# A change to a kernel

A Trainium2 kernel in raw Bass. Each change is traced through the code before it is run; then its result is given, and at the end why.

## The inputs

From the reference program:

~~~python
D_MODEL = 1024
BATCH = 1
SEQ = 512
DEPTH = 2
N_SUB = 3
HALF_STEP = 0.5
D_FF = 2816
CONV_WIDTH = 4
EPS = 1e-6
LRU_WIDTH = D_MODEL
LRU_HEADS = 8
LRU_BLOCK = LRU_WIDTH // LRU_HEADS
LRU_C = 8.0
SSD_WIDTH = D_MODEL
SSD_HEADDIM = 64
SSD_HEADS = SSD_WIDTH // SSD_HEADDIM
SSD_GROUPS = 2
SSD_STATE = 128
SSD_CHUNK = 128
SSD_CONV_DIM = SSD_WIDTH + 2 * SSD_GROUPS * SSD_STATE
HYB_SPLITS = (LRU_WIDTH, 2 * LRU_WIDTH, 2 * LRU_WIDTH + SSD_WIDTH, 2 * LRU_WIDTH + SSD_WIDTH + SSD_CONV_DIM)
HYB_IN = HYB_SPLITS[-1] + SSD_HEADS
HYB_OUT = LRU_WIDTH + SSD_WIDTH
MLSTM_WIDTH = 2 * D_MODEL
MLSTM_HEADS = 4
MLSTM_HEADDIM = MLSTM_WIDTH // MLSTM_HEADS
MLSTM_QKV_BLOCK = 4
MLSTM_CHUNK = 64
N_EVEN = (DEPTH + 1) // 2
N_ODD = DEPTH // 2
DEPTH_2 = 1
HEAD_DIM = 64
ATTN_GROUPS = ((128, 1), (512, 4), (2048, 16))
ATTN_HEADS_PER_GROUP = 4
ATTN_HEADS = ATTN_HEADS_PER_GROUP * len(ATTN_GROUPS)
ATTN_WIDTH = ATTN_HEADS * HEAD_DIM
ATTN_BLOCK = 128
ROPE_THETA = 500000.0
def setup_inputs(seed=0):
    out = dict(first_inputs(seed))
    for name, value in second_inputs(seed + 1).items():
        if name != "x":
            out[name + "_2"] = value
    return out
def setup_inputs(seed=0):
    import zlib
    import numpy as np
    out = dict(_drawn_inputs(seed))
    spreads = {}
    factors = {'lru_ba': 8.0,
     'lru_bx': 8.0,
     'ssd_conv_b': 2.992,
     'ssd_d': 3.202,
     'mlstm_conv_b': 3.139,
     'mlstm_norm_g': 2.741,
     'mlstm_skip': 4.074,
     'norm_mix_post_2': 3.839,
     'norm_ffn_pre_2': 3.513,
     'norm_ffn_post_2': 4.148,
     'iclr_a0_2': 5.989,
     'gn_w_2': 4.386,
     'gn_b_2': 8.0}
    for name, (base, spread) in spreads.items():
        noise = np.random.default_rng([zlib.crc32(name.encode()), seed]).standard_normal(out[name].shape)
        drawn = base * np.exp(spread * noise) if base else spread * noise
        out[name] = __import__('jax').numpy.asarray(drawn.astype(out[name].dtype))
    for name, factor in factors.items():
        out[name] = (out[name] * factor).astype(out[name].dtype)
    return out
~~~

## The kernel

This version passes the check below. Parts that the changes do not touch are left out, as marked.

~~~python
from contextlib import ExitStack, contextmanager
import numpy as np
import concourse.bass as bass
from concourse import mybir
F32 = mybir.dt.float32
F32R = mybir.dt.float32r
I32 = mybir.dt.int32
ALU = mybir.AluOpType
ACT = mybir.ActivationFunctionType
AX_X = mybir.AxisListType.X
P = 128
S = 512
# ... lines 13 to 26 left out
SSD_H, SSD_P, SSD_G = 16, 64, 2
SSD_PAIRS = SSD_H // SSD_G // 2
# ... lines 29 to 156 left out
def rolled(eng, n, body):
    if n > 2:
        with eng.Fori(0, n - 1) as i:
            body(i, False)
    elif n == 2:
        body(0, False)
    body(n - 1, True)
def gemm(K, w, kb, n_tiles, nxt, mm, pe_wait, act_evac=None, dve_evac=None, turn=4, post=None, side=None, head=None, squares=None, fetched=RING, fetch=RING):
# ... lines 165 to 168 left out
    with nc.Block() as block:
        @block.sync
        def _(sp):
# ... lines 172 to 184 left out
            rolled(sp, n, body)
        @block.scalar
        def _(act):
# ... lines 188 to 198 left out
            rolled(act, n, body)
        @block.vector
        def _(dve):
# ... lines 202 to 214 left out
            rolled(dve, n, body)
        @block.tensor
        def _(pe):
# ... lines 218 to 236 left out
            rolled(pe, n, body)
            if post:
                post(pe)
        if squares:
            @block.gpsimd
            def _(pool):
# ... lines 243 to 246 left out
                rolled(pool, DC // squares.per, body)
# ... lines 248 to 698 left out
def lru(K, proj, XB, GATE, wax, wax_loaded, dt_raw, dt_mm):
# ... lines 700 to 717 left out
    with nc.Block() as block:
        @block.sync
        def _(sp):
            with sp.Fori(0, DC // 2 - 1) as i:
# ... lines 722 to 725 left out
        def _(pe):
# ... lines 727 to 735 left out
            with pe.Fori(1, DC // 2) as i:
# ... lines 737 to 739 left out
        def _(act):
# ... lines 741 to 755 left out
            with act.Fori(1, DC // 2) as i:
# ... lines 757 to 760 left out
            with act.Fori(0, DC) as c:
                nc.scalar.activation(m2[:, bass.ds(c, 1), :], r_all[:, bass.ds(c, 1), :], ACT.Tanh, scale=lam[:, 3, bass.ds(c, 1)]).then_inc(a_done, 1)
            with act.Fori(0, DC) as c:
# ... lines 764 to 769 left out
        def _(dve):
# ... lines 771 to 781 left out
            with dve.Fori(0, DC // 2) as i:
# ... lines 783 to 788 left out
            with dve.Fori(0, DC) as c:
# ... lines 790 to 807 left out
def ssd(K, proj, XB, Z, B, dt):
# ... lines 809 to 821 left out
    arg, eb = [sb(f"arg{g}", [P, 2, S], 2 * g) for g in range(SSD_G)], [sb(f"eb{g}", [P, 2, S], 1) for g in range(SSD_G)]
# ... lines 823 to 832 left out
    N = {n: [K.sem(f"ssd_{n}{g}") for g in range(SSD_G)] for n in (
        "rows", "bc", "arg", "eb", "decay", "m", "cd", "xs", "xt", "xdt", "st_mm", "state", "y_mm", "y", "z")}
# ... lines 835 to 859 left out
            dve.wait_ge(wexp_done, 1)
            v.tensor_tensor(wst[:], wst[:], dt[:], ALU.mult).then_inc(wdone, 1)
            dve.wait_ge(tr_done, 1)
            v.tensor_copy(toks[:], K.ps[0][:, 0:3 * NT * H16].rearrange("p (k c h) -> p k c h", k=3, c=NT))
            dve.wait_ge(cb_done, 1)
            for g in range(SSD_G):
                v.tensor_copy(b_tok[:, g, :], K.ps[1 + g][:])
                v.tensor_tensor(cbm[:, g, :].rearrange("p (c l) -> p c l", c=NT), K.ps[3 + g][:].rearrange("p (c l) -> p c l", c=NT),
                                K.causal[:, None, :].to_broadcast([P, NT, P]), ALU.mult).then_inc(N["y"][g], 1)
        @block.tensor
        def _(pe):
            for g in range(SSD_G):
                bt, ct = proj[:, XB + DC + g, :], proj[:, XB + DC + SSD_G + g, :]
                for c in range(NT):
                    nc.tensor.transpose(K.ps[1 + g][:, c * P:(c + 1) * P], tile(bt, c), K.ident)
                    last = nc.tensor.matmul(K.ps[3 + g][:, c * P:(c + 1) * P], tile(bt, c), tile(ct, c), start=True, stop=True)
            last.then_inc(cb_done, 1)
            pe.wait_ge(wdone, 2)
            for k, t in enumerate((acs, dt, wst)):
                for c in range(NT):
                    last = nc.tensor.transpose(K.ps[0][:, (k * NT + c) * H16:(k * NT + c + 1) * H16], tile(t, c), K.ident[0:H16, 0:H16])
            last.then_inc(tr_done, 1)
            nc.tensor.matmul(K.ps[5][:, 0:NT * H16], K.ones[0:H16, :], diag[:], start=True, stop=True).then_inc(cb_done, 1)
    dcol = K.cols_at["ssd_d"][0]
    toks_v = toks[:]
    CD = [proj[:, XB + DC + SSD_G + g, :] for g in range(SSD_G)]
    BC, XT, ST, Y = (0, 1), 2, 2, 3
    ps = [[K.ps[4 * g + n] for n in range(4)] for g in range(SSD_G)]
    STATES = 1 + 2 * (NT - 2)
    groups = range(SSD_G)
    with nc.Block() as block:
        @block.gpsimd
        def _(pool):
            with pool.Fori(0, SSD_PAIRS) as i:
                for g in groups:
                    pool.wait_ge(N["y"][g], i + 1)
                    nc.gpsimd.tensor_copy(xs[g][:, None, :], proj[:, bass.ds(XB + g * SSD_PAIRS + i, 1), :]).then_inc(N["xs"][g], 1)
        @block.tensor
        def _(pe):
            with pe.Fori(0, SSD_PAIRS) as i:
                for g in groups:
                    pe.wait_ge(N["rows"][g], 2 * i + 2)
                    for hd in range(2):
                        last = nc.tensor.matmul(ps[g][BC[hd]][:], K.ones[0:H16, :], rows[g][:, hd, :], start=True, stop=True)
                    last.then_inc(N["bc"][g], 1)
                for g in groups:
                    pe.wait_ge(N["xs"][g], i + 1)
                    for c in range(NT):
                        last = nc.tensor.transpose(tile(ps[g][XT], c), tile(xs[g], c), K.ident)
                    last.then_inc(N["xt"][g], 1)
                for g in groups:
                    pe.wait_ge(N["xdt"][g], 2 * i + 2)
                    for c in range(NT - 1):
                        last = nc.tensor.matmul(tile(ps[g][ST], c), tile(b_tok[:, g, :], c), xw[g][:, c, :], start=True, stop=True)
                    last.then_inc(N["st_mm"][g], 1)
                for g in groups:
                    pe.wait_ge(N["m"][g], i + 1)
                    pe.wait_ge(N["cd"][g], i + 1)
                    pe.wait_ge(N["state"][g], STATES * i + STATES)
                    for hd in range(2):
                        lo, hi = hd * SSD_P, (hd + 1) * SSD_P
                        for c in range(NT):
                            dst = ps[g][Y][lo:hi, c * P:(c + 1) * P]
                            last = nc.tensor.matmul(dst, xdt[g][:, c, lo:hi], tile(arg[g][:, hd, :], c), start=True, stop=c == 0)
                            if c:
                                last = nc.tensor.matmul(dst, state[g][:, c - 1, lo:hi], tile(eb[g][:, hd, :], c), start=False, stop=True)
                    last.then_inc(N["y_mm"][g], 1)
        @block.scalar
        def _(act):
            with act.Fori(0, SSD_PAIRS) as i:
                for g in groups:
                    act.wait_ge(N["bc"][g], i + 1)
                    act.wait_ge(N["y"][g], i + 1)
                    for hd in range(2):
                        nc.scalar.activation(eb[g][:, hd, :], ps[g][BC[hd]][:], ACT.Exp).then_inc(N["eb"][g], 1)
                for g in groups:
                    act.wait_ge(N["arg"][g], 2 * NT * i + 2 * NT)
                    nc.scalar.activation(arg[g][:], arg[g][:], ACT.Exp).then_inc(N["decay"][g], 1)
        @block.vector
        def _(dve):
# ... lines 940 to 952 stand in the diff
                for g in groups:
                    dve.wait_ge(N["xt"][g], i + 1)
                    for k, t in ((1, xdt[g]), (2, xw[g])):
                        v.tensor_tensor(t[:].rearrange("p c (h w) -> p c h w", h=2), ps[g][XT][:].rearrange("p (c h w) -> p c h w", c=NT, h=2),
                                        toks_v[:, k, :, bass.ds(heads(g, i), 2)][:, :, :, None].to_broadcast([P, NT, 2, SSD_P]), ALU.mult).then_inc(N["xdt"][g], 1)
                for g in groups:
                    dve.wait_ge(N["st_mm"][g], i + 1)
                    v.tensor_copy(state[g][:, 0, :], ps[g][ST][:, 0:P]).then_inc(N["state"][g], 1)
                    for c in range(1, NT - 1):
                        dve.wait_ge(N["state"][g], STATES * i + 1 + 2 * (c - 1))
                        for hd in range(2):
                            lo, hi = hd * SSD_P, (hd + 1) * SSD_P
                            v.scalar_tensor_tensor(state[g][:, c, lo:hi], state[g][:, c - 1, lo:hi], edec[:, c, bass.ds(heads(g, i) + hd, 1)],
                                                   ps[g][ST][:, c * P + lo:c * P + hi], ALU.mult, ALU.add).then_inc(N["state"][g], 1)
# ... lines 967 to 972 stand in the diff
                    v.scalar_tensor_tensor(y, xs[g][:], K.cols[:, bass.ds(dcol + g * SSD_PAIRS + i, 1)], ps[g][Y][:], ALU.mult, ALU.add).then_inc(N["z"][g], 1)
# ... lines 974 to 979 stand in the diff
    hi = K.at("hyb_hi", [P, n, S], F32R, K.h_at)
    lo = K.at("hyb_lo", [P, n, S], F32R, K.arena)
    B = K.arena + HYB * S * 4
    sq = K.at("hyb_sq", [P, DC, S], F32, B)
    rstd = K.at("hyb_rstd", [P, SSD_G, S], F32, B + DC * S * 4)
    sq_done, sum_done, r_done, root_done, v_done, hi_done = (K.sem(f"hyb_{k}") for k in ("sq", "sum", "r", "root", "v", "hi"))
    per = DC // SSD_G
    ng = K.cols_at["ssd_norm_g"][0]
    with nc.Block() as block:
        @block.scalar
        def _(act):
            for g in range(SSD_G):
                nc.scalar.activation(sq[:, per * g:per * (g + 1), :], proj[:, GATE + DC + per * g:GATE + DC + per * (g + 1), :], ACT.Square).then_inc(sq_done, 1)
            with act.Fori(0, DC) as c:
                nc.scalar.activation(hi[:, bass.ds(c, 1), :], proj[:, bass.ds(GATE + c, 1), :], ACT.Copy).then_inc(hi_done, 1)
            for g in range(SSD_G):
                act.wait_ge(r_done, 2 * g + 2)
                nc.scalar.activation(rstd[:, g, :], rstd[:, g, :], ACT.Sqrt).then_inc(root_done, 1)
            with act.Fori(0, DC) as c:
                act.wait_ge(v_done, c + 1)
                nc.scalar.activation(hi[:, bass.ds(DC + c, 1), :], proj[:, bass.ds(GATE + DC + c, 1), :], ACT.Copy).then_inc(hi_done, 1)
        def low(eng, c):
            eng.tensor_tensor(lo[:, bass.ds(c, 1), :], proj[:, bass.ds(GATE + c, 1), :], hi[:, bass.ds(c, 1), :].bitcast(F32), ALU.subtract)
        @block.gpsimd
        def _(pool):
            with pool.Fori(0, DC) as c:
                pool.wait_ge(hi_done, c + 1)
                low(nc.gpsimd, c)
        @block.tensor
        def _(pe):
            for g in range(SSD_G):
                pe.wait_ge(sq_done, g + 1)
                for c in range(per):
                    last = nc.tensor.matmul(K.ps[g][:], K.ones, sq[:, per * g + c, :], start=c == 0, stop=c == per - 1)
                last.then_inc(sum_done, 1)
        @block.vector
        def _(dve):
            v = nc.vector
            for g in range(SSD_G):
                dve.wait_ge(sum_done, g + 1)
                v.tensor_scalar(rstd[:, g, :], K.ps[g][:], 1.0 / (per * P), EPS, ALU.mult, ALU.add).then_inc(r_done, 1)
                dve.wait_ge(r_done, 2 * g + 1)
                v.reciprocal(rstd[:, g, :], rstd[:, g, :]).then_inc(r_done, 1)
            for g in range(SSD_G):
                dve.wait_ge(root_done, g + 1)
                with dve.Fori(per * g, per * (g + 1)) as c:
                    y = proj[:, bass.ds(GATE + DC + c, 1), :]
                    v.scalar_tensor_tensor(y, y, K.cols[:, bass.ds(ng + c, 1)], rstd[:, g:g + 1, :], ALU.mult, ALU.mult).then_inc(v_done, 1)
            with dve.Fori(DC, 2 * DC) as c:
                dve.wait_ge(hi_done, c + 1)
                low(v, c)
    def mm(k, j):
        kc = (j % 2) * DC + k
        return hi[:, kc, :], lo[:, kc, :], j // 2, kc == 0, kc == n - 1
    project(K, K.dram["w_hout"], DC, 2, mm, nxt, lambda o: K.coef[:, bass.ds(o, 1)], Squares(K, "hyb", K.arena + n * S * 4))
def mlstm(K, nxt, head):
    nc, d = K.nc, K.dram
    A = K.arena
    PAD = S + CONV - 1
    xm = K.at("ml_xm", [P, MLC, PAD], F32, A)
    xc = K.at("ml_xc", [P, MLC, S], F32, A + MLC * PAD * 4)
    B = A + MLC * (PAD + S) * 4
    at = [B]
    def sb(name, shape):
        t = K.at("ml_" + name, shape, F32, at[0])
        at[0] += (int(np.prod(shape[1:])) * 4 + 31) // 32 * 32
        return t
    r_row, m_row = sb("r_row", [ML_H, S]), sb("m_row", [ML_H, S])
    ccol = sb("ccol", [P, NT, ML_H])
    sel = sb("sel", [P, S])
    bd = sb("bd", [P, HC, 3 * P])
    mix = at[0]
    q, k, v, e = (sb(n, [P, HC, S]) for n in "qkve")
    pad_done = K.sem("ml_pad_zeroed")
    with nc.Block() as block:
        @block.vector
        def _(dve):
            nc.vector.memset(xm[:, :, 0:CONV - 1], 0.0).then_inc(pad_done, 1)
    ae, de = conv_evacs(K, xm, xc, 0, 0, "ml_conv_w", "ml_conv_b", MLC, ring=False)
    stream_out(K, d["w_xm"], MLC, (d["w_z"], DC), ae, de, head=head, fetch=ML_FETCH)
# ... lines 1060 to 1084 left out
def ml_gates(K, xm, xc, r_row, m_row, ccol, base):
# ... lines 1086 to 1095 left out
    through = K.at("mlg_through", [P, MLC * 4 * ML_F], F32, K.w_raw_at + ML_FETCH * SLOT_BYTES)
# ... lines 1097 to 1103 left out
    with nc.Block() as block:
        @block.sync
        def _(sp):
# ... lines 1107 to 1111 left out
            with sp.Fori(0, parts // 2 - 1) as i:
# ... lines 1113 to 1124 left out
        def _(pe):
# ... lines 1126 to 1137 left out
            with pe.Fori(1, parts // 2) as i:
# ... lines 1139 to 1151 left out
        def _(dve):
            v = nc.vector
            link = Chain(dve, order)
            with dve.Fori(0, parts // 2) as i:
# ... lines 1156 to 1178 left out
def ml_heads(K, xm, xc, r_row, m_row, ccol, sel, bd, q, k, v, e):
    nc, d = K.nc, K.dram
    names = ("bd_free", "xs", "q_mm", "k_mm", "q", "k", "v_mm", "v", "sel", "bc", "arg", "e", "s_mm", "s", "den_mm", "rec", "num_mm", "h",
             "mean_mm", "hc", "sq", "var_mm", "r", "root", "mu", "normed")
    N = {n: K.count("mlh_" + n) for n in names}
# ... lines 1184 to 1190 left out
    with nc.Block() as block:
        @block.sync
        def _(sp):
# ... lines 1194 to 1196 left out
            with sp.Fori(0, ML_H - 1) as h:
# ... lines 1198 to 1200 left out
        def _(pool):
            with pool.Fori(0, ML_H) as h:
# ... lines 1203 to 1205 left out
        def _(pe):
            mmul = nc.tensor.matmul
            with pe.Fori(0, ML_H) as h:
# ... lines 1209 to 1225 left out
                mmul(K.ps[4][:], K.ones[rows, :], sel[rows, :], start=True, stop=True).then_inc(N["bc"].sem, 1)
# ... lines 1227 to 1232 left out
                mmul(K.ps[5][:], K.ones[rows, :], sel[rows, :], start=True, stop=True).then_inc(N["bc"].sem, 1)
# ... lines 1234 to 1250 left out
        def _(act):
            with act.Fori(0, ML_H) as h:
# ... lines 1253 to 1267 left out
        def _(dve):
            vv = nc.vector
            with dve.Fori(0, ML_H) as h:
# ... lines 1271 to 1275 left out
                dve.wait_ge(N["bc"].sem, 2 * h + 1)
# ... lines 1277 to 1292 left out
                dve.wait_ge(N["bc"].sem, 2 * h + 2)
# ... lines 1294 to 1459 left out
def attention(K, p1, o_hi, o_lo, base):
# ... lines 1461 to 1513 left out
    N = {n: K.count("ath_" + n) for n in names}
    for g in range(GROUPS):
# ... lines 1516 to 1522 left out
        with nc.Block() as block:
            @block.gpsimd
            def _(pool):
                with pool.Fori(0, 2) as i:
# ... lines 1527 to 1529 left out
            def _(pe):
                with pe.Fori(0, 2) as i:
# ... lines 1532 to 1559 left out
            def _(act):
                with act.Fori(0, 2) as i:
# ... lines 1562 to 1571 left out
            def _(dve):
# ... lines 1573 to 1575 left out
                with dve.Fori(0, 2) as i:
# ... lines 1577 to 1626 left out
    order2, ln_done, tr_done, e_done, bc_done, fin, hi_done = (K.count("atw_order"), *(K.sem("atw_" + n) for n in ("ln", "tr", "e", "bc", "fin", "hi")))
# ... lines 1628 to 1681 left out
def rwkv(K, lora, rkv, base):
# ... lines 1683 to 1692 left out
    kc, bc, ac, rc, bonus = ([sb(name, [P, S]), K.at(f"rw_{name}1", [P, S], F32, raw + n * S * 4)] for n, name in enumerate(names))
# ... lines 1694 to 1723 left out
    N = {n: K.count("rw_" + n) for n in PER}
# ... lines 1725 to 1752 left out
    def turns(eng, turn):
        turn(0, 0, False, True)
        with eng.Fori(0, DC // 2 - 1) as i:
# ... lines 1756 to 1762 left out
    with nc.Block() as block:
        @block.sync
        def _(sp):
# ... lines 1766 to 1770 left out
            with sp.Fori(0, DC - 2) as i:
# ... lines 1772 to 1796 left out
        def _(pe):
# ... lines 1798 to 1827 left out
            def turn(i, x, finish, prepare):
# ... lines 1829 to 1860 left out
                for n, (src, name, k) in enumerate(((vs, "vs", 1), (ac[x], "dec", 3), (kc[x], "dec", 4), (bc[x], "dec", 5))):
# ... lines 1862 to 1871 left out
                for hd in range(2):
                    if hd == 1:
                        after(pe, i, "tok", 4)
                    scores(hd, 0, bc[x], ac[x])
                    scores(hd, 1, ac[x], bc[x])
# ... lines 1877 to 1900 left out
                for hd in range(2):
                    scores(hd, 2, bc[x], rc[x])
# ... lines 1903 to 1947 left out
        def _(act):
# ... lines 1949 to 1963 left out
            def decays(i, x):
                after(act, i, "csm", 3)
                after(act, i, "rk_mm", 1)
                sig(A(rc[x][:], bc[x][:], ACT.Exp), "exp")
                sig(A(pm[x][:], mid[:], ACT.Exp), "exp")
                act.wait_ge(N["exp"].sem, PER["exp"] * i + 1)
                sig(A(bc[x][:], bc[x][:], ACT.Exp, scale=-1.0), "exp")
# ... lines 1971 to 2020 left out
        def _(dve):
# ... lines 2022 to 2027 left out
            def decay_sum(i, x):
# ... lines 2029 to 2031 left out
                for t in range(NT):
                    sig(v.tensor_tensor_scan(tl(bc[x], t), K.ones, tl(log_w, t), 0.0, ALU.mult, ALU.add), "cs")
            def key_rate(i, x):
# ... lines 2035 to 2037 left out
                sig(v.tensor_copy(mid[:], t4(bc[x][:])[:, :, P // 2 - 1]), "csm")
            def centre(i, x):
                after(dve, i, "csm", 1)
                sig(v.tensor_tensor(t4(bc[x][:]), t4(bc[x][:]), mid[:, :, None].to_broadcast([P, NT, P]), ALU.subtract), "csm")
# ... lines 2042 to 2045 left out
                sig(v.tensor_tensor(ac[x][:], bc[x][:], log_w[:], ALU.subtract), "csm")
# ... lines 2047 to 2061 left out
            def decayed(i, x):
# ... lines 2063 to 2067 left out
                sig(v.tensor_tensor(kc[x][:], kc[x][:], bc[x][:], ALU.mult), "dec")
                after(dve, i, "dec", 4)
                after(dve, i, "kkn", 4)
                sig(v.tensor_tensor(bc[x][:], bc[x][:], a[:], ALU.mult), "dec")
# ... lines 2072 to 2243 left out
    I = {k: np.asarray(v) for k, v in I.items()}
# ... lines 2245 to 2341 left out
~~~

## The check

Each version is built for the chip and then run in the instruction-level simulator with its race detector on. The run must end, and the outputs must be finite and agree with the reference within bounds. A version can fail by a data race, a semaphore race, a deadlock, NaN or inf, wrong values, a read of memory that it has not written, or a refusal by the build. The simulator fills memory that was never written with NaN and refuses most reads of bytes that still belong to an earlier tile.

## Change 1, to the kernel above

~~~diff
--- before.py
+++ after.py
@@ -940,13 +940,14 @@
             v = nc.vector
             def heads(g, i):
                 return 2 * SSD_PAIRS * g + 2 * i
-            with dve.Fori(0, SSD_PAIRS) as i:
+            def one_hot(i):
                 for g in groups:
                     for hd in range(2):
                         v.tensor_scalar(rows[g][:, hd, :], acs[:], K.consts[0:H16, bass.ds(heads(g, i) + hd, 1)], None, ALU.mult).then_inc(N["rows"][g], 1)
+            def pairs(i, last):
                 for g in groups:
-                    dve.wait_ge(N["eb"][g], 2 * i + 2)
                     for hd in range(2):
+                        dve.wait_ge(N["eb"][g], 2 * i + hd + 1)
                         for c in range(NT):
                             v.tensor_scalar(tile(arg[g][:, hd, :], c), tile(ps[g][BC[hd]], c), toks[:, 0, c, bass.ds(heads(g, i) + hd, 1)], 0.0,
                                             ALU.subtract, ALU.min).then_inc(N["arg"][g], 1)
@@ -967,6 +968,8 @@
                     dve.wait_ge(N["decay"][g], i + 1)
                     v.tensor_tensor(arg[g][:], arg[g][:], cbm[:, g:g + 1, :].to_broadcast([P, 2, S]), ALU.mult).then_inc(N["m"][g], 1)
                     v.tensor_tensor(eb[g][:], eb[g][:], CD[g][:, None, :].to_broadcast([P, 2, S]), ALU.mult).then_inc(N["cd"][g], 1)
+                if not last:
+                    one_hot(i + 1)
                 for g in groups:
                     dve.wait_ge(N["y_mm"][g], i + 1)
                     y = xdt[g][:].rearrange("p c w -> p (c w)")
@@ -974,6 +977,8 @@
                     dve.wait_ge(N["z"][g], i + 1)
                     zc = proj[:, bass.ds(Z + g * SSD_PAIRS + i, 1), :]
                     v.tensor_tensor(zc, zc, y[:, None, :], ALU.mult).then_inc(N["y"][g], 1)
+            one_hot(0)
+            rolled(dve, SSD_PAIRS, pairs)
 def hybrid_out(K, proj, GATE, nxt):
     nc = K.nc
     n = 2 * DC
~~~

### Trace

1. The diff, in order.
   - Hunk 1a: the DVE loop head becomes `one_hot(i)`, which writes `rows[g]` (16 partitions, 2 x 512) and increments `N["rows"]`.
   - Hunk 1b: the rest becomes `pairs(i, last)`. The wait on `N["eb"][g]` for `2 * i + 2` becomes one wait per head for `2 * i + hd + 1`. It guards reads of banks `ps[g][0]` and `ps[g][1]`.
   - Hunk 2: `one_hot(i + 1)` runs after the `m` and `cd` multiplies and before the wait on `y_mm`, except on the last trip.
   - Hunk 3: `one_hot(0)`, then `rolled(dve, SSD_PAIRS, pairs)`.

2. Trip counts. SSD_PAIRS = 16 // 2 // 2 = 4. `rolled` gives `Fori(0, 3)` with last False, then `body(3, True)`. `one_hot` thus runs for 0, then 1, 2, 3. Columns `heads(g, i) + hd` run 0..7 for g = 0 and 8..15 for g = 1. Each `N["rows"][g]` reaches 2, 4, 6, 8. PE waits `2 * i + 2`, the same numbers, so no pair is missing or doubled.

3. Is `rows[g]` overwritten while PE still reads it? PE reads it in the `K.ones[0:H16, :]` matmuls, and the last one increments `bc`. ACT waits `bc >= i + 1`, then posts two `eb` increments. DVE reaches `one_hot(i + 1)` only after `eb >= 2 * i + 2` for both groups (the hd = 1 waits). For i = 0: bc = 1, eb = 2, then the new rows are written. A semaphore chain covers it.

4. PE can now issue pair i+1's `bc` matmuls before pair i's final Y work. They write banks 0, 1, 4, 5. Who may still read those?
   - ACT's Exp from `ps[g][BC[hd]]`: finished, since DVE passed `eb >= 2 * i + 2` before the new rows.
   - DVE's `arg` subtracts: the DVE waits `decay >= i + 1`, and ACT posts decay only after `arg >= 2 * NT * i + 2 * NT`, 8 for i = 0. Both groups' decay waits stand in the loop before `one_hot(i + 1)`. The reads have completed, and no queue order is relied on.
   - DVE's Y evacuation reads `ps[g][3]`, banks 3 and 7. The Trainium skill's PSUM page puts collisions at bank and quadrant; these banks differ from the ones PE writes.

5. Does the early `bc` let ACT overwrite `eb[g]` while PE's y matmuls of pair i read it? ACT still has `act.wait_ge(N["y"][g], i + 1)`. With the 1 from the earlier block, pair 1 needs 2, which comes only after `zc` of pair 0, itself after `y_mm >= 1`. The removed coupling is carried by this wait.

6. The split wait. For hd = 0, `eb >= 2 * i + 1`: could another increment meet it? Only ACT posts `eb`, twice per pair, hd 0 first; the PSUM page calls the ScalarE queue strict FIFO. At i = 2 the values are 5 and 6. While DVE reads `ps[g][0]`, ACT may read `ps[g][1]`: different banks. For hd = 1 the wait is the full value, so that bank is not shared either.

7. `arg[g][:, 0, :]` is now written after the first Exp. Its earlier readers are pair i-1's y matmuls; DVE itself waited for `y_mm` of that pair. DVE's in-place write to `eb[g]` comes after the full `2 * i + 2` and `decay`, so ACT's second Exp write is complete.

8. Other early effects of PE running ahead. The transpose into bank 2 or 6 still waits `xs >= i + 2` in pair i+1, and Pool waits `y >= i + 2` first. The Y bank's next write waits on `m`, posted by DVE after its own `z` of the previous pair. Nothing else in PE's stream moved.

9. Cycle? `one_hot(i + 1)` adds no wait. DVE on pair i waits `y_mm`, which needs `m`, `cd`, `state`, all issued before it. On the last trip no rows are written and PE has no fifth wait.

10. Operands and names. With integer i = 3, `bass.ds(14, 1)` and `bass.ds(14, 2)` stay within 16 heads. `last` is not reassigned in the printed DVE body; `heads` and `groups` are in scope. `acs` and `K.consts` are only read in these lines. The placement of `rows` lies in left-out lines, so an overlap cannot be judged; no printed line shows one.

11. Forecast: the riskiest new access is PE's early overwrite of the BC banks, closed by `dve.wait_ge(N["decay"][g], i + 1)` together with the `eb` waits. No fault was found, so a pass is expected.

Verdict before the run: it passes the check (chance of passing: 91 in 100).

### Result

The version passed the check.

## Why change 1 passed

A near version failed with a data race:

~~~text
PsumBankConflict: PSUM bank conflict (core 0): DVE READ(bank0) and the earlier Activation READ(bank0) both use PSUM bank 0, partitions 0-31, and nothing orders them: the earlier instruction is Activation instruction #258 and engine DVE is only synchronized with Activation instructions through #257.
Prior Instruction I-4298 : ACT Activation wait:S[ssd_y0]>=R[Activation_tmp_4294] out=[dt.float32@ssd_eb0_4088_set:[[1024, 128], [1, 512]]] in=[dt.float32@bank0_set:[[512, 128], [1, 512]], 0, 1, 0] func=ActivationFunctionType.Exp  update:S[ssd_eb0]++1
[cut]
~~~

From that version to this one:

~~~diff
--- before.py
+++ after.py
@@ -947,6 +947,6 @@
             def pairs(i, last):
                 for g in groups:
-                    dve.wait_ge(N["bc"][g], i + 1)
                     for hd in range(2):
+                        dve.wait_ge(N["eb"][g], 2 * i + hd + 1)
                         for c in range(NT):
                             v.tensor_scalar(tile(arg[g][:, hd, :], c), tile(ps[g][BC[hd]], c), toks[:, 0, c, bass.ds(heads(g, i) + hd, 1)], 0.0,
@@ -968,5 +968,4 @@
                     dve.wait_ge(N["decay"][g], i + 1)
                     v.tensor_tensor(arg[g][:], arg[g][:], cbm[:, g:g + 1, :].to_broadcast([P, 2, S]), ALU.mult).then_inc(N["m"][g], 1)
-                    dve.wait_ge(N["eb"][g], 2 * i + 2)
                     v.tensor_tensor(eb[g][:], eb[g][:], CD[g][:, None, :].to_broadcast([P, 2, S]), ALU.mult).then_inc(N["cd"][g], 1)
                 if not last:
~~~

The weakest point is that ACT and DVE both read the broadcast banks. ACT's Exp reads `ps[g][BC[hd]]` into `eb[g]`, and DVE's subtract reads the same bank into `arg[g]`. In the near version DVE waited before this read only for `N["bc"][g]`, which PE posts when its matmuls are done; its wait on `eb` came later, before the `cd` multiply. That orders DVE after the write, but not against ACT's read. The message names the pair: Activation I-4298, an Exp on bank 0 that updates `ssd_eb0`, and a DVE read of bank 0. DVE was synchronized only through Activation #257, and the earlier instruction is #258.

This version waits `dve.wait_ge(N["eb"][g], 2 * i + hd + 1)` before each head. Only ACT's two Exps post `eb`, head 0 first, so the value `2 * i + 1` means the Exp on `BC[0]` has completed, and `2 * i + 2` the one on `BC[1]`. While DVE reads `BC[0]`, ACT may read `BC[1]`, another bank. The kernel before the change waited for `2 * i + 2` before either head, which also covered both.

The deciding rule is on the Trainium skill's PSUM page: two engines must not access one bank and quadrant at once, reads against reads included. The message applies the same rule.

The trace in hindsight. The forecast was right. Step 6 decided it: its values 5 and 6 at i = 2, and "different banks", are what separates this version from the near one. Step 11 names "PE's early overwrite of the BC banks" as the riskiest access, while the near version's fault was the ACT and DVE shared read; step 6 had closed that. Step 10 left the placement of `rows` open because those lines are left out; the pass shows no conflict there in the simulator. The early row writes of steps 3 and 4 also ran clean there. A run on the chip: not run.

To carry over. When a wait before a PSUM read is split or moved, check that it still orders the read after every other engine's access to the same bank, reads included, and not only after the matmul that wrote it.
